# A change to a kernel

A Trainium2 kernel in raw Bass. Each change is traced through the code before it is run; then its result is given, and at the end why.

## The inputs

From the reference program:

~~~python
D_MODEL = 2048
BATCH = 1
SEQ = 1024
DEPTH = 1
DEC_BATCH = 8
DEC_SEQ = 16
PAST_LEN = 2048
CHUNK = 64
D_MIX = D_MODEL
D_GROUP = D_MIX // 4
ATT_HEADS = 8
ATT_DH = D_GROUP // ATT_HEADS
BAND = 8
REL_CLIP = 128
ML_HEADS = 4
ML_DH = D_GROUP // ML_HEADS
CONV_W = 3
S5_GROUP_CH = 16
S5_GROUPS = D_GROUP // S5_GROUP_CH
S5_STATE = 64
NORM_EPS = 1e-6
SPLITS = (D_GROUP,) * 4 + (D_GROUP,) * 5 + (2 * ML_HEADS,) + (D_GROUP,) * 4 + (D_GROUP,) * 2
D_IN = 15 * D_GROUP + 2 * ML_HEADS
kernel_name = "hybrid_streaming_encoder_step"
~~~

The reference program's inputs, by name, type and shape:

~~~text
x_prompt: float32 [1, 1024, 2048]
x_sample: float32 [8, 16, 2048]
cache_attn_k: float32 [1, 8, 512, 8, 64]
cache_attn_v: float32 [1, 8, 512, 8, 64]
state_mlstm_C: float32 [1, 8, 4, 128, 128]
state_mlstm_n: float32 [1, 8, 4, 128]
state_mlstm_m: float32 [1, 8, 4]
state_conv: float32 [1, 8, 2, 512]
state_s5_re: float32 [1, 8, 32, 64]
state_s5_im: float32 [1, 8, 32, 64]
norm_g: float32 [1, 2048]
w_in: float32 [1, 2048, 7688]
w_out: float32 [1, 2048, 2048]
attn_rel_bias: float32 [1, 8, 257]
mlstm_b_if: float32 [1, 8]
conv_w: float32 [1, 3, 512]
s5_A_re: float32 [1, 32, 64]
s5_A_im: float32 [1, 32, 64]
s5_log_dt: float32 [1, 32]
s5_B_re: float32 [1, 32, 64, 16]
s5_B_im: float32 [1, 32, 64, 16]
s5_C_re: float32 [1, 32, 16, 64]
s5_C_im: float32 [1, 32, 16, 64]
s5_D: float32 [1, 512]
s5_w_glu: float32 [1, 512, 512]
s5_b_glu: float32 [1, 512]
final_norm_g: float32 [2048]
~~~

## The kernel

This version passes the check below. Parts that the changes do not touch are left out, as marked.

~~~python
import concourse.bass as bass
from concourse import mybir
from contextlib import ExitStack
D = 2048
NP, NSTR, DT = 1024, 8, 16
NS = NSTR * DT
NT = NP + NS
TT = NT // 128
KT = D // 128
GC = NT // 3
BAND_KEYS = 640
SK = 512 + DT
LC = 8
NCP = NP // LC
NCS = NS // LC
NC = NCP + NCS
EPS = 1e-6
NEG = -1e30
TWO_PI = 6.283185307179586
PI_LO = 3.1415925
def T_SU(i, kind): return i
def T_ATT(i, kind): return 4 + 4 * i + kind
def T_MQ(i, kind): return 20 + i
def T_KV(i, kind): return 24 + 2 * i + kind
def T_S5(i, kind): return 32 + 3 * i + kind
def T_CE(i, kind): return 44 + 2 * i + kind
def T_CF(i, kind): return 52 + 2 * i + kind
NTILES = 60
def encoder_program(nc, x_all, w_in_t, w_gate, w_out_t, g_in, g_out, bias_p, bias_s, b_if, m_init,
# ... lines 30 to 33 left out
    F = mybir.dt.float32
    R = mybir.dt.float32r
    I32 = mybir.dt.int32
    ACT = mybir.ActivationFunctionType
    ALU = mybir.AluOpType
    AX = mybir.AxisListType.X
    ds = bass.ds
    def dram(name, shape):
        return nc.dram_tensor(name, shape, F, kind="Internal").ap()
# ... lines 43 to 47 left out
    with top:
        def sem(name):
            return top.enter_context(nc.semaphore(name))
        def sb(stack, name, shape, dt=F):
            return stack.enter_context(nc.sbuf_tensor(name, shape, dt))
# ... lines 53 to 79 left out
        PW = sb(top, "PW", [128, 2, LC + 1, 16])
        E1 = sb(top, "E1", [128, 2, 16])
        s5k = sb(top, "s5k", [128, 3, 16])
        G = top.enter_context(nc.psum_tensor("G", [128, 3, 512], F))
        X = top.enter_context(nc.psum_tensor("X", [128, 5, 512], F))
# ... lines 85 to 145 left out
        u4 = [sb(st4, f"u4{st}", [128, LC, NC]) for st in (0, 1, 3)]
        AC = sb(st4, "AC", [128, 2, 4, LC, 32])
        VT = sb(st4, "VT", [128, 2, LC, 128])
        T1 = VT[:, :, :, :].rearrange("p r t n -> p (r t n)")[:, 0:NT]
        Kt = sb(st4, "Kt", [128, 2, 4, 32])
        E5 = sb(st4, "E5", [128, 2, 4, NCP + 1])
        XS = sb(st4, "XS", [128, 2, 4, NC])
        u4.insert(2, XS[:, :, :, :].rearrange("p r s n -> p (r s) n"))
        wq = sb(st4, "wq", [128, 2, 4, 32])
        BC = sb(st4, "BC", [128, 2, 2, 4, 32])
# ... lines 156 to 158 left out
        SX = wqf[:, 0:128].rearrange("p (o r s n) -> p o r s n", o=2, r=2, s=4)
        FO = wqf[:, 128:200].rearrange("p (r s n) -> p r s n", r=2, s=4)
# ... lines 161 to 163 left out
        WT = sb(st5, "WT", [128, 4, 128])
# ... lines 165 to 175 left out
        EM = sb(st5m, "EM", [128, 4, 128])
        CT = sb(st5m, "CT", [128, 4, 129])
# ... lines 178 to 251 left out
        s5c = sem("s5c")
# ... lines 253 to 259 left out
        x5_mm = sem("x5_mm")
        u4_in = [sem(f"u4_in{st}") for st in range(4)]
        ca_done = sem("ca_done")
        xs_done = sem("xs_done")
        y5_mm = sem("y5_mm")
        t1_done = sem("t1_done")
# ... lines 266 to 310 left out
        kv_out = sem("kv_out")
        def gemm_segs(step, steps, tiles):
            cuts = steps if isinstance(steps, tuple) else [n * 6 * tiles // steps for n in range(steps + 1)]
            for s in range(cuts[step], cuts[step + 1]):
                yield s // 6, (s % 6) // 3, s % 3
        def tail_segs(a, b):
            for s in range(a, b):
                yield T_CF(0, 0) + s // 6, (s % 6) // 3, s % 3
        def glu_pieces(n):
            return (GLU_AT + n // 2, GLU_AT + n // 2 + n % 2)
        def band(g):
            return max(0, g - 4), min(g + 1, 5)
        def pslot(h, t):
            return (3 + h, 128 * t) if t < 4 else (2, 128 * h)
        def yslot(p):
            return (0, 1, 3, 2)[p]
        def outbank(c, a):
            return G[:, a] if c % 2 == 0 else X[:, a]
        class Chain:
            def __init__(self, eng, on, base=0):
                self.eng, self.on, self.base, self.count = eng, on, base, 0
            def __call__(self, ins):
                self.count += 1
                ins.then_inc(self.on, 1)
                self.eng.wait_ge(self.on, self.base + self.count)
        def rows_of_streams(a):
            return a[:, NP:NT].rearrange("p (b t) -> p b t", b=NSTR)
        def conv_in(eng, e, own, f):
            eng.wait_ge(cv_in, 48 * f + 64)
            own(e.tensor_tensor(cub[:, 2:], cv[:, 1, 0:NP], cv[:, 2, 0:NP], ALU.mult))
            own(e.tensor_tensor(cus[:, :, 2:], rows_of_streams(cv[:, 1]), rows_of_streams(cv[:, 2]), ALU.mult))
        def conv_taps(e, own, f):
            outs = (cy[:, 0:NP], rows_of_streams(cy))
            for j in range(3):
                for o, x in zip(outs, (cub[:, j:j + NP], cus[:, :, j:j + DT])):
                    if j == 0:
                        own(e.tensor_scalar(o, x, cw[:, 0, f:f + 1], None, ALU.mult))
                    else:
                        own(e.scalar_tensor_tensor(o, x, cw[:, j, f:f + 1], o, ALU.mult, ALU.add))
        def conv_z(eng, e, own, f):
            eng.wait_ge(cb_in, 32 * f + 32)
            own(e.tensor_tensor(cy, cy, cv[:, 3], ALU.mult))
        def conv_b(e, f):
            e.tensor_tensor(cy, cy, cv[:, 0], ALU.mult).then_inc(cv_done, 1)
        block = top.enter_context(nc.Block())
        @block.sync
        def _(sp):
            def load_w(T, kh):
                sp.wait_ge(w_split, 2 * T + kh + 1)
                sp.dma_start(wr[:, kh], w_in_t[T, :, 8 * kh:8 * kh + 8, :]).then_inc(wraw[kh], 16)
            def store_u(T, j):
                sp.wait_ge(evac_done, 3 * T + j + 4)
                if isinstance(T, int) and T <= T_SU(3, 0):
                    sp.dma_start(uT[T].rearrange("p (i n) -> p i n", i=LC)[:, :, GC // LC * j:GC // LC * (j + 1)],
                                 ev[:, j].rearrange("p (i n) -> p i n", i=LC)).then_inc(u_stored[j], 16)
                else:
                    sp.dma_start(uT[T, :, GC * j:GC * j + GC], ev[:, j]).then_inc(u_stored[j], 16)
            def gemm(T, kh, j, more=True):
                if j == 0 and more:
                    load_w(T + 1, kh)
                if kh == 1:
                    store_u(T, j)
            def stored(T):
                for j in range(3):
                    sp.wait_ge(u_stored[j], 16 * T + 32)
            def gemms(base, step, steps, tiles, last=False):
                for t, kh, j in gemm_segs(step, steps, tiles):
                    gemm(base + t, kh, j, not (last and t == tiles - 1))
            def load_x(t, s):
                sp.wait_ge(xt_mm, 4 * t + 4)
                sp.dma_start(xin[:, s], x_all[ds(t * 128, 128), :]).then_inc(x_in[s], 16)
# ... lines 382 to 409 left out
            def load_pair(i):
                sp.wait_ge(s_mm, 8 * i + 1)
                stored(4 + 4 * i + 1)
                sp.dma_start(aq[:, :], uT[4 + 4 * i, :, 0:NP]).then_inc(qk_in, 16)
                sp.dma_start(ak[:, :], uT[5 + 4 * i, :, 0:NP]).then_inc(qk_in, 16)
                sp.wait_ge(s_add, 8 * i + 1)
                sp.dma_start(abias[:, :, :], bias_p[ds(2 * i, 2)].rearrange("h p n -> p h n")).then_inc(ab_in, 16)
                stored(4 + 4 * i + 2)
                sp.dma_start(av[:, :], uT[6 + 4 * i, :, 0:NP]).then_inc(v_in, 16)
            def load_keys(b):
                sp.wait_ge(s_mm, 33)
                sp.wait_ge(kt_mm, 4 * b + 4)
                sp.dma_start(kc[:, :, :], k_cache[b].rearrange("(t p) n -> p t n", p=128)).then_inc(kc_in, 16)
# ... lines 423 to 436 left out
            sp.wait_ge(gt_dve, GATE_END)
            sp.wait_ge(s5c, S5_PREP)
            load_pair(0)
            gemms(5, 2, 3, 3)
# ... lines 441 to 450 left out
            for n, dst in enumerate((sq, sk, sv, sz)):
                for i in range(4):
                    sp.dma_start(dst[:, i], uT[T_ATT(i, n), :, NP:NT]).then_inc(ss_in, 16)
            sp.dma_start(sbias[:, :], bias_s).then_inc(ss_in, 16)
            def streams(i, last):
                for s in range(2):
                    b = 2 * i + s
                    sp.wait_ge(so_mm, 2 * b + 2)
                    sp.dma_start(vc[:, :, :], v_cache[b].rearrange("(t p) n -> p t n", p=128)).then_inc(vc_in, 16)
                    if not (last and s == 1):
                        load_keys(b + 1)
                    gemms(24 + 2 * i, s, 2, 2)
# ... lines 463 to 470 left out
            def load_u4(f, st):
                for g in range(4):
                    sp.dma_start(u4[st][32 * g:32 * g + 32, g:LC, :],
                                 uT[f, 32 * st:32 * st + 32].rearrange("p (i n) -> p i n", i=LC)[:, 0:LC - g, :]).then_inc(u4_in[st], 16)
            def load_bc(f):
                sp.dma_start(BC[:, 0], s5_b[:, :, ds(4 * f, 4), :]).then_inc(bc_in, 16)
                sp.dma_start(BC[:, 1], s5_c[:, :, ds(4 * f, 4), :]).then_inc(bc_in, 16)
            def load_s0(f):
                sp.dma_start(s0[:, :, :, :], s5_s0[:, :, ds(4 * f, 4), :]).then_inc(s5_in, 16)
                sp.dma_start(dD, s5_d[:, ds(4 * f, 4), :].rearrange("c s n -> c (s n)")).then_inc(s5_in, 16)
            def s5(f, last):
                sp.wait_ge(t1_done, 3 * f + 3)
                load_u4(f, 2)
                gemms(32 + 3 * f, 0, S5_CUTS[f], 3)
                gemms(32 + 3 * f, 1, S5_CUTS[f], 3)
                for n, (t, kh, j) in enumerate(gemm_segs(2, S5_CUTS[f], 3)):
# ... lines 487 to 492 left out
                    gemm(32 + 3 * f + t, kh, j)
                sp.wait_ge(xs_done, f + 2)
                sp.dma_start(s5_last[:, :, ds(4 * f, 4), :], FO).then_inc(g5_stored, 16)
                if not last:
                    load_s0(f + 1)
                sp.wait_ge(t1_done, 3 * f + 6)
                sp.dma_start(gS5[f], T1).then_inc(g5_stored, 16)
                gemms(32 + 3 * f, 3, S5_CUTS[f], 3)
            load_bc(0)
# ... lines 502 to 506 left out
            sp.wait_ge(g5_stored, 144)
            sp.wait_ge(y5_mm, 12)
            def load_chunk(c, s):
                sp.wait_ge(my_done, c + 1)
                for n, heads in enumerate((uT[20:24], uT[24:31:2], uT[25:32:2])):
                    sp.dma_start(mqkv[:, s, n], heads[:, :, ds(c * 128, 128)].rearrange("h p n -> p h n")).then_inc(mq_in[s], 16)
                sp.dma_start(bc[:, s].rearrange("p k h n -> p (k h) n"),
                             rows[:, :, ds(c * 128, 128)].rearrange("k h n -> (k h) n").unsqueeze(0).broadcast_to([128, 8, 128])).then_inc(mq_in[s], 16)
            def mlstm(i):
                for s in range(2):
                    c = 2 * i + s
                    sp.wait_ge(my_done, c + 2)
                    for n in range(2):
                        sp.dma_start(moz[:, n], uT[32 + n:42 + n:3, :, ds(c * 128, 128)].rearrange("h p n -> p h n")).then_inc(mo_in, 16)
                    load_chunk(c + 1, 1 - s)
                    for u in range(3):
                        gemms(44 + 2 * i, 3 * s + u, 6, 2)
                    sp.wait_ge(my_done, c + 3)
                    sp.dma_start(yT[4:8, :, ds(c * 128, 128)].rearrange("h p n -> p h n"), yb[:, :, :]).then_inc(my_stored, 16)
# ... lines 526 to 528 left out
            def pieces(a, b):
                for T, kh, j in tail_segs(a, b):
                    gemm(T, kh, j, T < NTILES - 1)
# ... lines 532 to 574 left out
            def load_conv(f):
                sp.dma_start(cv[:, 1], uT[T_CE(f, 0)]).then_inc(cv_in, 16)
                stored(T_CF(f, 0))
                sp.dma_start(cv[:, 2], uT[T_CF(f, 0)]).then_inc(cv_in, 16)
                sp.dma_start(cus[:, :, 0:2], conv_buf[f]).then_inc(cv_in, 16)
                sp.dma_start(cv[:, 3], uT[T_CE(f, 1)]).then_inc(cb_in, 16)
            def load_conv_b(f):
                stored(T_CF(f, 1))
                sp.dma_start(cv[:, 0], uT[T_CF(f, 1)]).then_inc(cb_in, 16)
            def store_conv(f):
                sp.wait_ge(cv_done, f + 1)
                sp.dma_start(yT[8 + f], cy).then_inc(cv_out, 16)
                sp.dma_start(conv_p[f], cub[:, NP:NP + 2]).then_inc(cv_out, 16)
                sp.dma_start(conv_s[f], cus[:, :, DT:DT + 2]).then_inc(cv_out, 16)
            def load_out_w(t, c, kh):
                for p in range(4 * kh, 4 * kh + 4):
                    sp.wait_ge(olo_done, 32 * t + 8 * c + p + 1)
                    sp.dma_start(orw[:, p % 4], w_out_t[c, :, 2 * p:2 * p + 2, :]).then_inc(ow_in[p % 4], 16)
            def load_y(t, p):
                sp.wait_ge(ylo_done, 4 * t + p + 1)
                sp.dma_start(yr[:, yslot(p)], yT[4 * p:4 * p + 4, :, t * GC:t * GC + GC].rearrange("k p n -> p k n")).then_inc(y_in[p], 16)
# ... lines 596 to 686 left out
        def _(pe):
            mm = nc.tensor.matmul
            tr = nc.tensor.transpose
            def gemm(T, kh, j, first=False):
# ... lines 691 to 704 left out
                elif j == 2:
                    last.then_inc(half0_mm, 1)
            def gemms(base, step, steps, tiles):
                for t, kh, j in gemm_segs(step, steps, tiles):
                    gemm(base + t, kh, j)
            pe.wait_ge(const_done, 13)
            def xpose(t, s):
                pe.wait_ge(xn_done, t + 1)
                for qd in range(4):
                    pe.wait_ge(h_done, 4 * t + qd + 1)
                    for k in range(4):
                        last = tr(X[:, qd, 128 * k:128 * k + 128],
                                  xin[:, s, 512 * qd + 128 * k:512 * qd + 128 * k + 128], ident[:, :])
                    last.then_inc(xt_mm, 1)
# ... lines 719 to 758 left out
            def attention(i, last_pair):
# ... lines 760 to 765 left out
                for g in range(8):
# ... lines 767 to 779 left out
                    for h in range(2):
                        for t in range(nk):
                            bk, c0 = pslot(h, t)
                            last = tr(X[:, bk, c0:c0 + 128], aS[:, g % 2, h, 128 * t:128 * t + 128], ident[:, :])
                    last.then_inc(tp_mm, 1)
                    for t, kh, j in tg[1:2]:
# ... lines 786 to 848 left out
            for f in range(4):
                gemms(32 + 3 * f, 0, S5_CUTS[f], 3)
                pe.wait_ge(sy_done, 9)
                pe.wait_ge(ab_done, f + 1)
                pe.wait_ge(t1_done, 3 * f + 3)
                for ri in range(2):
                    for hf in range(2):
                        for st in range(4):
                            last = tr(X[:, 2 * ri + hf, 128 * st:128 * st + 128],
                                      AC[:, ri, st, 4 - 4 * hf:8 - 4 * hf].rearrange("p t c -> p (t c)"), ident[:, :])
                        last.then_inc(vt5_mm, 1)
                for st in range(4):
                    for t in range(LC):
                        o = X[32 * (t % 4):32 * (t % 4) + 32, 4, 128 * (t // 4) + 32 * st:128 * (t // 4) + 32 * st + 32]
                        mm(o, AC[:, 0, st, t], BC[:, 1, 0, st], start=True, stop=False)
                        last = mm(o, AC[:, 1, st, t], BC[:, 1, 1, st], start=False, stop=True)
                last.then_inc(k5_mm, 1)
                gemms(32 + 3 * f, 1, S5_CUTS[f], 3)
                pe.wait_ge(vt5_ev, 4 * f + 4)
                pe.wait_ge(k5_ev, f + 1)
                for st in range(4):
                    pe.wait_ge(u4_in[st], 64 * f + 64)
                    for ri in range(2):
                        for hf in range(2):
                            for o, n in ((X[:, ri, 128 * st:128 * st + 128], slice(0, NCP)),
                                         (X[:, 4, XS5 + 64 * ri + 16 * st:XS5 + 64 * ri + 16 * st + NCS], slice(NCP, NC))):
                                last = mm(o, VT[:, ri, 4 * hf + st], u4[st][:, 3 + 4 * hf, n], start=(hf == 0), stop=(hf == 1))
                last.then_inc(x5_mm, 1)
                for bk, (i0, i1) in enumerate(Y5_BANKS):
                    for hf in range(2):
                        a = max(i0, 4 * hf)
                        if a < i1:
                            for st in range(4):
                                last = mm(X[32 * st:32 * st + 32, 2 + bk, NC * (a - i0):NC * (i1 - i0)], Kt[:, hf, st],
                                          u4[st][:, a - 4 * hf:i1 - 4 * hf, :].rearrange("p a n -> p (a n)"), start=(hf == 0), stop=False)
                last.then_inc(toep_mm, 1)
                gemms(32 + 3 * f, 2, S5_CUTS[f], 3)
                pe.wait_ge(ca_done, f + 2)
                pe.wait_ge(xs_done, f + 2)
                for bk, (i0, i1) in enumerate(Y5_BANKS):
                    for i in range(i0, i1):
                        for ri in range(2):
                            for st in range(4):
                                last = mm(X[32 * st:32 * st + 32, 2 + bk, NC * (i - i0):NC * (i - i0) + NC],
                                          AC[:, ri, st, i], XS[:, ri, st, :], start=False, stop=(i == i1 - 1 and ri == 1))
                    last.then_inc(y5_mm, 1)
                gemms(32 + 3 * f, 3, S5_CUTS[f], 3)
            def ml_front(qkv, waits):
                waits()
                for h in range(4):
                    last = tr(X[:, 3, 128 * h:128 * h + 128], qkv[2][:, h], ident[:, :])
                last.then_inc(vn_mm, 1)
                for h in range(4):
                    last = tr(X[:, 4, 128 * h:128 * h + 128], qkv[1][:, h], ident[:, :])
                last.then_inc(kn_mm, 1)
                for h in range(4):
                    last = mm(X[:, 0, 128 * h:128 * h + 128], qkv[1][:, h], qkv[0][:, h], start=True, stop=True)
                last.then_inc(st_mm, 1)
            with pe.Fori(0, 4) as i:
                for s in range(2):
                    c = 2 * i + s
                    def waits():
                        pe.wait_ge(t1_done, 15)
                        pe.wait_ge(mq_in[s], 64 * i + 64)
                        pe.wait_ge(ct_done, c + 1)
                        pe.wait_ge(hn_done, c + 1)
                        pe.wait_ge(my_done, c + 2)
# ... lines 916 to 935 left out
            def waits():
                pe.wait_ge(mq_in[0], 64 * 5)
                pe.wait_ge(ct_done, 9)
                pe.wait_ge(hn_done, 9)
                pe.wait_ge(my_done, 10)
            def pieces(a, b):
                for T, kh, j in tail_segs(a, b):
                    gemm(T, kh, j)
# ... lines 944 to 950 left out
            for h in range(4):
                pe.wait_ge(c_in[h % 2], 16 * (h // 2) + 16)
                if h:
                    pe.wait_ge(cu_done, h)
                for hf in range(2):
                    for b in range(4):
                        last = tr(X[:, hf, 128 * b:128 * b + 128], cnat[:, h % 2, 4 * hf + b], ident[:, :])
                    last.then_inc(ctt_mm, 1)
                pieces(HEAD_AT + 3 * h, HEAD_AT + 3 * h + 1)
# ... lines 960 to 962 left out
                for b in (0, 2, 4, 6, 1, 3, 5, 7):
                    pair = slice(32 * (b // 2), 32 * (b // 2) + 32)
                    mm(o[pair], qm[:, 128 * b + 32 * (b // 2):128 * b + 32 * (b // 2) + 32], ct8[:, b], start=(b % 2 == 0), stop=False)
                mm(o, WT[:, h], vn1[:, h], start=False, stop=True).then_inc(tp_done, 1)
                pe.wait_ge(wkm_done, h + 1)
                for hf in range(2):
                    last = mm(X[:, hf], vn1[:, h, 0:128],
                              wkm[:, 4 * hf:4 * hf + 4].rearrange("p b k -> p (b k)"), start=True, stop=True)
                last.then_inc(cu_mm, 1)
                if h:
# ... lines 973 to 1015 left out
        def _(act):
            fn = nc.scalar.activation
            def evac(T, kh, j, func, scale=1.0):
                if kh == 1:
                    act.wait_ge(bank_full, 3 * T + j + 4)
                    act.wait_ge(u_stored[j], 16 * T + 16)
                    fn(ev[:, j], G[:, j, 0:GC], func, scale=scale).then_inc(evac_done, 1)
            def evacs(base, step, steps, funcs):
                for t, kh, j in gemm_segs(step, steps, len(funcs)):
                    evac(base + t, kh, j, *funcs[t])
            COPY, SILU, SIGM = (ACT.Copy,), (ACT.Silu,), (ACT.Sigmoid,)
            def square(t):
                act.wait_ge(x_in[t % 4], 16 * (t // 4) + 16)
                fn(hlo[:, :, 128 * t:128 * t + 128], xin[:, t % 4].rearrange("p (k n) -> p k n", k=KT), ACT.Square,
                   accum_out=stat[:, 0, t:t + 1]).then_inc(sq_done, 1)
            def root(t):
                act.wait_ge(ms_done, t + 1)
                fn(stat[:, 2, t:t + 1], stat[:, 1, t:t + 1], ACT.Sqrt).then_inc(rms_done, 1)
            def high(t):
                for qd in range(4):
                    act.wait_ge(xt_mm, 4 * t + qd + 17)
                    fn(hhi[:, 4 * qd:4 * qd + 4, 128 * t:128 * t + 128], X[:, qd].rearrange("p (k n) -> p k n", k=4),
                       ACT.Copy).then_inc(hhi_done, 1)
# ... lines 1039 to 1047 left out
            def evac_su(T):
                for j in range(3):
                    act.wait_ge(bank_full, 3 * T + j + 4)
                    act.wait_ge(u_stored[j], 16 * T + 16)
                    fn(ev[:, j].rearrange("p (i n) -> p n i", i=LC), G[:, j, 0:GC].rearrange("p (n i) -> p n i", i=LC),
                       ACT.Copy).then_inc(evac_done, 1)
# ... lines 1054 to 1057 left out
            def evac_tile(T, func):
                for kh in range(2):
                    for j in range(3):
                        evac(T, kh, j, func)
# ... lines 1062 to 1085 left out
            def exps(i, g):
                n = 128 * band(g)[1]
                act.wait_ge(s_max, 8 * i + g + 1)
                for h in range(2):
                    last = fn(aS[:, g % 2, h, 0:n], aS[:, g % 2, h, 0:n], ACT.Exp, bias=ast[:, g % 2, h:h + 1],
                              accum_out=ast[:, g % 2, 2 + h:3 + h])
                last.then_inc(e_done, 1)
            def attention(i, last_pair):
                for src, dst in ((k_cache, k_shift), (v_cache, v_shift)):
                    act.dma_start(dst[ds(2 * i, 2)].rearrange("b r n -> r b n"),
                                  src[ds(2 * i, 2), DT:512, :].rearrange("b r n -> r b n")).then_inc(outs_done, 16)
                act.wait_ge(tp_mm, 9 * i + 2)
                fn(avn[:, :, :].rearrange("p a n -> p (a n)"), X[:, 3:5, :].rearrange("p a n -> p (a n)"), ACT.Copy).then_inc(tp_evac, 1)
                for g in range(8):
                    nk = band(g)[1]
                    T, kh = 8 + 4 * i + g // 2, g % 2
                    func = ACT.Silu if g // 2 == 3 and not last_pair else ACT.Copy
                    if g < 7:
                        exps(i, g + 1)
# ... lines 1105 to 1130 left out
                    fn(sS[:, :], sS[:, :], ACT.Exp, bias=sst[:, 0:1], accum_out=sst[:, 1:2]).then_inc(ss_e, 1)
                    act.wait_ge(pt_mm, b + 1)
                    fn(sPT[:, :], X[:, 2], ACT.Copy).then_inc(pt_ev, 1)
                    fn(sPN[:, :], X[0:DT, 3, 0:128], ACT.Copy).then_inc(pt_ev, 1)
                    scale = (128 ** -0.5, 1.0)[s]
                    evac(24 + 2 * i + s, 1, 0, ACT.Copy, scale)
                    act.wait_ge(so_mm, 2 * b + 4)
                    fn(sO, X[:, 4, 0:128], ACT.Copy).then_inc(pt_ev, 1)
                    evac(24 + 2 * i + s, 1, 1, ACT.Copy, scale)
                    evac(24 + 2 * i + s, 1, 2, ACT.Copy, scale)
            for f in range(4):
                evacs(32 + 3 * f, 0, S5_CUTS[f], [SIGM, SILU, SILU])
                for e in range(4):
                    act.wait_ge(vt5_mm, 4 * f + e + 1)
                    fn(VT[:, e // 2, 4 * (e % 2):4 * (e % 2) + 4].rearrange("p a n -> p (a n)"), X[:, e],
                       ACT.Copy).then_inc(vt5_ev, 1)
                evacs(32 + 3 * f, 1, S5_CUTS[f], [SIGM, SILU, SILU])
                evacs(32 + 3 * f, 2, S5_CUTS[f], [SIGM, SILU, SILU])
                for bk, (i0, i1) in enumerate(Y5_BANKS):
                    act.wait_ge(y5_mm, 3 * f + bk + 1)
                    fn(T1[:, NC * i0:NC * i1], X[:, 2 + bk, 0:NC * (i1 - i0)], ACT.Gelu_apprx_tanh).then_inc(t1_done, 1)
                evacs(32 + 3 * f, 3, S5_CUTS[f], [SIGM, SILU, SILU])
            with act.Fori(0, 4) as i:
                for s in range(2):
                    c = 2 * i + s
                    evacs(44 + 2 * i, 3 * s, 6, [COPY, SILU])
                    act.wait_ge(vn_mm, c + 1)
                    fn(vn1[:, :, 0:128], X[:, 3].rearrange("p (h n) -> p h n", h=4), ACT.Copy).then_inc(vn_done, 1)
                    act.wait_ge(d_done, c + 1)
                    fn(EM[:, :, :], EM[:, :, :], ACT.Exp).then_inc(em_done, 1)
                    for u in (1, 2):
                        evacs(44 + 2 * i, 3 * s + u, 6, [COPY, SILU])
            def pieces(a, b):
                for T, kh, j in tail_segs(a, b):
                    evac(T, kh, j, ACT.Copy)
            pieces(0, 1)
            act.wait_ge(vn_mm, 9)
            fn(vn1[:, :, 0:128], X[:, 3].rearrange("p (h n) -> p h n", h=4), ACT.Copy).then_inc(vn_done, 1)
            act.wait_ge(d_done, 9)
# ... lines 1170 to 1172 left out
            for h in range(4):
                if h:
                    act.wait_ge(tp_done, h)
                for hf in range(2):
                    act.wait_ge(ctt_mm, 2 * h + hf + 1)
                    fn(ct8[:, 4 * hf:4 * hf + 4, 0:128], X[:, hf].rearrange("p (b n) -> p b n", b=4),
                       ACT.Copy).then_inc(ctt_ev, 1)
                pieces(HEAD_AT + 3 * h, HEAD_AT + 3 * h + 3)
# ... lines 1181 to 1189 left out
            def high_y(t, kh):
                for p in (2 * kh, 2 * kh + 1):
                    act.wait_ge(y_in[p], 16 * t + 16)
                    if p < 2:
                        act.wait_ge(ou_mm, 4 * t + 1)
                    else:
                        act.wait_ge(ob_mm, 12 * t + 1)
                    fn(yhi[:, 4 * p:4 * p + 4], yr[:, yslot(p)], ACT.Copy).then_inc(yhi_done, 1)
            def high_w(t, c, kh):
                for p in range(4 * kh, 4 * kh + 4):
                    act.wait_ge(ow_in[p % 4], 16 * (8 * t + 2 * c + kh) + 16)
                    if kh == 0:
                        act.wait_ge(ou_mm, 4 * t + c + 1)
                    else:
                        act.wait_ge(ob_mm, 12 * t + 3 * c + 1)
                    fn(ohi[:, kh, 2 * (p % 4):2 * (p % 4) + 2], orw[:, p % 4], ACT.Copy).then_inc(ohi_done, 1)
            def high(t, c):
                for kh in range(2):
                    if c == 0:
                        high_y(t, kh)
                    high_w(t, c, kh)
# ... lines 1211 to 1229 left out
        def _(dve):
            v = nc.vector
            tt, stt, tsc, cp = v.tensor_tensor, v.scalar_tensor_tensor, v.tensor_scalar, v.tensor_copy
            MUL, ADD, SUB, MAX, MIN = ALU.mult, ALU.add, ALU.subtract, ALU.max, ALU.min
            dve.wait_ge(g_loaded, 16)
            def mean(t):
                dve.wait_ge(sq_done, t + 1)
                tsc(stat[:, 1, t:t + 1], stat[:, 0, t:t + 1], 1.0 / D, EPS, MUL, ADD).then_inc(ms_done, 1)
            def rstd(t):
                dve.wait_ge(rms_done, t + 1)
                v.reciprocal(stat[:, 3, t:t + 1], stat[:, 2, t:t + 1]).then_inc(rstd_done, 1)
            def norm(t):
                dve.wait_ge(rstd_done, t + 1)
                stt(xin[:, t % 4], xin[:, t % 4], stat[:, 3, t:t + 1], gb[:, :], MUL, MUL).then_inc(xn_done, 1)
            def low(t):
                for qd in range(4):
                    dve.wait_ge(hhi_done, 4 * t + qd + 1)
                    sl = (slice(None), slice(4 * qd, 4 * qd + 4), slice(128 * t, 128 * t + 128))
                    tt(hlo[sl], X[:, qd].rearrange("p (k n) -> p k n", k=4), hhi[sl].bitcast(F), SUB).then_inc(h_done, 1)
            for t in range(2):
# ... lines 1250 to 1294 left out
            def per_chunk(out, a, small):
                for sl, n, so in ((slice(0, NP), 128, slice(0, 8)), (slice(NP, NT), DT, slice(8, 16))):
                    g(tt(out[:, sl].rearrange("p (c n) -> p c n", n=n), a[:, sl].rearrange("p (c n) -> p c n", n=n),
                         small[:, so].unsqueeze(2).broadcast_to([4, 8, n]), ADD))
# ... lines 1299 to 1308 left out
            C3 = TWO_PI - C1 - C2
            def reduce_angle(dst, src, whole):
                c5(tsc(smi[:, :], src, 1.0 / TWO_PI, None, MUL))
                c5(cp(whole, smi[:, :]))
                c5(stt(dst, whole, -C1, src, MUL, ADD))
                c5(stt(dst, whole, -C2, dst, MUL, ADD))
                c5(stt(dst, whole, -C3, dst, MUL, ADD))
                c5(tsc(dst, dst, -PI_LO, PI_LO, MAX, MIN))
            def quarter_turn(dst, src):
                c5(tsc(dst, src, -1.0, None, MUL))
                c5(tt(dst, dst, src, MAX))
                return tsc(dst, dst, -1.0, TWO_PI / 4, MUL, ADD)
# ... lines 1321 to 1380 left out
            def normalise(i, g):
                n = 128 * band(g)[1]
                dve.wait_ge(e_done, 8 * i + g + 1)
                v.reciprocal(ast[:, g % 2, 4:6], ast[:, g % 2, 2:4]).then_inc(r_done, 1)
                dve.wait_ge(r_done, 8 * i + g + 1)
                for h in range(2):
                    last = tsc(aS[:, g % 2, h, 0:n], aS[:, g % 2, h, 0:n], ast[:, g % 2, 4 + h:5 + h], None, MUL)
                last.then_inc(p_done, 1)
            def attention(i, last_pair):
                for g in range(8):
# ... lines 1391 to 1399 left out
                    dve.wait_ge(o_mm, 8 * i + g + 1)
                    qs = slice(128 * g, 128 * g + 128)
                    tt(az[:, qs], X[:, 4, 0:128], az[:, qs], MUL).then_inc(y_done, 1)
            add_max(0, 0)
# ... lines 1404 to 1433 left out
            for st in (0, 1, 3):
                for g in range(1, 4):
                    last = v.memset(u4[st][32 * g:32 * g + 32, 0:g, :], 0.0)
            last.then_inc(zero_done, 1)
            dve.wait_ge(zero_done, 2)
            Va = VT[:, 0].rearrange("p (a b) n -> p a b n", a=2)
            Vb = VT[:, 1].rearrange("p (a b) n -> p a b n", a=2)
            We = VT[:, 1, 4:8].rearrange("p (r a) (b n) -> p r (a b) n", r=2, b=2)
            with dve.Fori(0, 4) as f:
                c5 = Chain(dve, s5c, S5_PREP + f * S5_STEPS)
                st4s = ds(4 * f, 4)
                dve.wait_ge(bc_in, 32 * f + 32)
                c5(tsc(BC[:, 1, 1], BC[:, 1, 1], -1.0, None, MUL))
                Bb = [VT[:, 1, 1 + n].rearrange("p (s c) -> p s c", s=4) for n in range(2)]
                w = VT[:, 1, 3].rearrange("p (s c) -> p s c", s=4)
                co_re, co_im = (s5k[:, n, st4s].unsqueeze(2).broadcast_to([128, 4, 32]) for n in (1, 2))
                c5(tt(Bb[0], BC[:, 0, 0], co_re, MUL))
# ... lines 1451 to 1458 left out
                m = 1
                while m < NCP:
                    a, b = slice(1, m + 1), slice(m + 1, 2 * m + 1)
                    mul = [E5[:, n:n + 1, :, m:m + 1].broadcast_to([128, 2, 4, m]) for n in range(2)]
                    w = We[:, :, :, 0:m]
# ... lines 1464 to 1467 left out
                    m *= 2
                dve.wait_ge(t1_done, 3 * f + 3)
                dve.wait_ge(g5_stored, 32 * f + 16)
                for g in range(1, 4):
                    v.memset(u4[2][32 * g:32 * g + 32, 0:g, :], 0.0)
                ACv = [AC[:, n].rearrange("p s t c -> p t s c") for n in range(2)]
                full = [128, LC, 4, 32]
                pw = [[PW[:, n, o:o + LC, st4s].unsqueeze(3).broadcast_to(full) for n in range(2)] for o in range(2)]
                Bx = [x.unsqueeze(1).broadcast_to(full) for x in Bb]
                w = VT[:, 0].rearrange("p t (s c) -> p t s c", s=4)
                c5(tt(ACv[0], pw[0][0], Bx[0], MUL))
                c5(tt(w, pw[0][1], Bx[1], MUL))
# ... lines 1480 to 1484 left out
                dve.wait_ge(k5_mm, f + 1)
                c5(cp(Kt[:, :, :, :].rearrange("p h s c -> p (h s c)"), X[:, 4, 0:256]))
                dve.wait_ge(s5_in, 32 * f + 48)
                tt(Kt[0:32, 0].rearrange("p s c -> p (s c)"), X[0:32, 4, 0:128], dD, ADD).then_inc(k5_ev, 1)
                dve.wait_ge(k5_ev, f + 1)
                Cx = [BC[:, 1, n] for n in range(2)]
                def add_product(out, m, op):
                    for t in range(0, LC, 2):
                        im = PW[:, 1, 1 + t:3 + t, st4s].unsqueeze(3).broadcast_to([128, 2, 4, 32])
                        c5(tt(wq[:, :, :, :], im, Cx[m].unsqueeze(1).broadcast_to([128, 2, 4, 32]), MUL))
                        last = tt(out[:, t:t + 2], out[:, t:t + 2], wq[:, :, :, :], op)
                        if t < LC - 2:
                            c5(last)
                    return last
                c5(tt(ACv[0], pw[1][0], Cx[0].unsqueeze(1).broadcast_to(full), MUL))
                c5(tt(ACv[1], pw[1][0], Cx[1].unsqueeze(1).broadcast_to(full), MUL))
                c5(add_product(ACv[0], 1, ADD))
                add_product(ACv[1], 0, SUB).then_inc(ca_done, 1)
                dve.wait_ge(ca_done, f + 2)
                dve.wait_ge(x5_mm, f + 1)
                Xp = X[:, 0:2, :].rearrange("p r (s n) -> p r s n", s=4)
                Xs = X[:, 4, XS5:XS5 + 128].rearrange("p (r s n) -> p r s n", r=2, s=4)
                Ex = [E5[:, n:n + 1, :, 0:NCP].broadcast_to([128, 2, 4, NCP]) for n in range(2)]
                c5(tt(Va, Xp, Ex[0], MUL))
                c5(tt(Vb, Xp, Ex[1], MUL))
                c5(tt(Va[:, 0], Va[:, 0], Vb[:, 1], SUB))
                c5(tt(Va[:, 1], Va[:, 1], Vb[:, 0], ADD))
                for n in range(2):
                    for st in range(4):
                        r8 = s5k[:, 0, ds(4 * f + st, 1)]
                        c5(v.tensor_tensor_scan(Vb[:, n, st], r8.broadcast_to([128, NCP]), Va[:, n, st], 0.0, MUL, ADD))
                dve.wait_ge(toep_mm, f + 1)
                after = XS[:, :, :, 1:NCP + 1]
                c5(v.memset(XS[:, :, :, 0:1], 0.0))
                c5(tt(after, Vb, Ex[0], MUL))
                c5(tt(Va, Vb, Ex[1], MUL))
                c5(tt(after[:, 0], after[:, 0], Va[:, 1], ADD))
                c5(tt(after[:, 1], after[:, 1], Va[:, 0], SUB))
                c5(cp(FO[:, :, :, 8], XS[:, :, :, NCP]))
                A8 = [PW[:, n:n + 1, LC, st4s].unsqueeze(3).broadcast_to([128, 2, 4, 8]) for n in range(2)]
                c5(cp(XS[:, :, :, NCP:NC:2], s0[:, :, :, :]))
                for step in range(2):
                    src = XS[:, :, :, NCP + step:NC:2]
                    c5(tt(SX[:, 0], src, A8[0], MUL))
                    c5(tt(SX[:, 1], src, A8[1], MUL))
                    c5(tt(SX[:, 0, 0], SX[:, 0, 0], SX[:, 1, 1], SUB))
                    c5(tt(SX[:, 0, 1], SX[:, 0, 1], SX[:, 1, 0], ADD))
                    if step == 0:
                        c5(tt(XS[:, :, :, NCP + 1:NC:2], SX[:, 0], Xs[:, :, :, 0:NCS:2], ADD))
                    else:
                        tt(FO[:, :, :, 0:8], SX[:, 0], Xs[:, :, :, 1:NCS:2], ADD).then_inc(xs_done, 1)
                assert c5.count == S5_STEPS, c5.count
            dve.wait_ge(g5_stored, 144)
            for z in (v.memset(CT[:, :, :], 0.0), v.memset(vn1[:, :, 128:129], 1.0)):
                z.then_inc(zero_done, 1)
            dve.wait_ge(zero_done, 4)
            def ml_gates(c, s, mask):
                for h in range(4):
                    last = stt(EM[:, h], bc[:, s, 0, h], col[:, ds(c, 1), 2, h], mask[:, :], ADD, ADD)
                last.then_inc(d_done, 1)
                tt(q2[:, :, :], mqkv[:, s, 0], bc[:, s, 1], MUL).then_inc(q2_done, 1)
            def ml_mid(c, k_scaled, wt_out, em):
                dve.wait_ge(kn_mm, c + 1)
                kx = X[:, 4].rearrange("p (h n) -> p h n", h=4)
                k_scaled(kx).then_inc(wk_done, 1)
                dve.wait_ge(em_done, c + 1)
                dve.wait_ge(st_mm, c + 1)
                tt(wt_out, em, X[:, 0].rearrange("p (h n) -> p h n", h=4), MUL).then_inc(wt_done, 1)
            def ml_norm(c, d2, h_out):
                P = X[:, 2:4, 0:258].rearrange("p a (h n) -> p a h n", h=2)
                den = d2[:, 0].rearrange("p (a h) -> p a h", a=2)
                inv = d2[:, 1].rearrange("p (a h) -> p a h", a=2)
                floor = col[:, ds(c, 1), 0].rearrange("p o (a h) -> p (o a) h", a=2)
                k = Chain(dve, den_c, 4 * c)
                k(tsc(den, P[:, :, :, 128], -1.0, None, MUL))
                k(tt(den, P[:, :, :, 128], den, MAX))
                k(tt(den, den, floor, MAX))
                k(v.reciprocal(inv, den))
                tt(h_out.rearrange("p (a h) n -> p a h n", a=2), P[:, :, :, 0:128],
                   inv.unsqueeze(3).broadcast_to([128, 2, 2, 128]), MUL).then_inc(hn_done, 1)
# ... lines 1565 to 1597 left out
            def spread_head(h):
                if h:
                    dve.wait_ge(cn_mm, h)
                    dve.wait_ge(tp_done, h)
                cp(ct8[:, :, 128], nin[:, h]).then_inc(ctt_ev, 1)
                cp(qm[:, :].rearrange("p (b n) -> p b n", b=NSTR)[:, :, 0:DT],
                   q2[:, h].rearrange("p (b n) -> p b n", b=NSTR)).then_inc(qm_done, 1)
                tt(wkm[:, :, :], wsk[:, h:h + 1].broadcast_to([128, NSTR, 128]),
                   wsm[:, h].unsqueeze(2).broadcast_to([128, NSTR, 128]), MUL).then_inc(wkm_done, 1)
            for h in range(4):
# ... lines 1608 to 1613 left out
                dve.wait_ge(cu_mm, h + 1)
                for hf in range(2):
                    cs = cnat[:, s, 4 * hf:4 * hf + 4].rearrange("p b k -> p (b k)")
                    last = tt(cs, cs, X[:, hf], ADD)
                last.then_inc(cu_done, 1)
                dve.wait_ge(cn_mm, h + 1)
# ... lines 1620 to 1626 left out
            def glu(f):
                z = gsz[:, f % 2]
                dve.wait_ge(sg_done, 3 * f + 6)
                tt(gsg[:, :], gsg[:, :], gl[:, f], MUL).then_inc(gm_done, 1)
                dve.wait_ge(gm_done, f + 1)
                dve.wait_ge(gz_in[f % 2], 16 * (f // 2) + 16)
                zn = z.rearrange("p (n i) -> p n i", i=LC)
                tt(zn, zn, gsg[:, :].rearrange("p (i n) -> p n i", i=LC), MUL).then_inc(gy_done, 1)
# ... lines 1635 to 1646 left out
            def low_y(t, kh):
                for p in (2 * kh, 2 * kh + 1):
                    dve.wait_ge(yhi_done, 4 * t + p + 1)
                    tt(ylo[:, 4 * p:4 * p + 4], yr[:, yslot(p)], yhi[:, 4 * p:4 * p + 4].bitcast(F), SUB).then_inc(ylo_done, 1)
            def low_w(t, c, kh):
                for p in range(4 * kh, 4 * kh + 4):
                    dve.wait_ge(ohi_done, 32 * t + 8 * c + p + 1)
                    sl = (slice(None), kh, slice(2 * (p % 4), 2 * (p % 4) + 2))
                    tt(olo[sl], orw[:, p % 4], ohi[sl].bitcast(F), SUB).then_inc(olo_done, 1)
            def low(t, c):
                for kh in range(2):
                    if c == 0:
                        low_y(t, kh)
                    low_w(t, c, kh)
# ... lines 1661 to 1667 left out
            for t in range(3):
                for c in range(4):
# ... lines 1670 to 1674 left out
                    for a in range(3):
                        dve.wait_ge(ob_mm, 12 * t + 3 * c + a + 2)
                        cs = slice(512 * c, 512 * c + 512)
                        tt(xo[:, a, cs], outbank(c, a), xo[:, a, cs], ADD).then_inc(xa_done, 1)
                dve.wait_ge(oq_done, 12 * t + 12)
                v.reduce_sum(fst[:, :, 4], fst[:, :, 0:4], AX).then_inc(ms_done, 1)
                dve.wait_ge(ms_done, TT + 2 * t + 1)
                tsc(fst[:, :, 5], fst[:, :, 4], 1.0 / D, EPS, MUL, ADD).then_inc(ms_done, 1)
                dve.wait_ge(rms_done, TT + t + 1)
                v.reciprocal(fst[:, :, 7], fst[:, :, 6]).then_inc(rstd_done, 1)
                dve.wait_ge(rstd_done, TT + t + 1)
                dve.wait_ge(f_stored, 48 * t + 16)
                for a in range(3):
                    stt(fo[:, a], xo[:, a], fst[:, a, 7:8], go[:, :], MUL, MUL).then_inc(f_done, 1)
HEAD_AT, TURN_AT, GLU_AT, CONV_AT, LAST = 3, 15, 22, 28, 48
GATE_ABS, GATE_ROWS, GATE_ARGS, GATE_DSEL, GATE_END = 6, 26, 32, 33, 37
GATE_WINT, GATE_R = 6, 8
S5_CUTS = ((0, 8, 10, 18, 18), (0, 4, 6, 15, 18), (0, 4, 6, 15, 18), (0, 4, 6, 15, 18))
S5_PREP, S5_STEPS = 56, 89
Y5_BANKS = ((0, 3), (3, 6), (6, 8))
XS5 = 288
_OUTS = [("y_all", (NT, D)), ("kv_new", (4, 2, 128, 640)), ("k_shift", (NSTR, 512 - DT, 512)),
         ("v_shift", (NSTR, 512 - DT, 512)), ("c_prompt", (4, 128, 128)), ("n_prompt", (128, 4)),
         ("m_last", (4, 16)), ("c_stream", (4, 128, NSTR, 128)), ("n_stream", (128, 4, NSTR)),
         ("conv_p", (4, 128, 2)), ("conv_s", (4, 128, NSTR, 2)), ("s5_last", (128, 2, 16, 9))]
def kernel(**inputs):
    import numpy as np
    import concourse.bacc as bacc
    from concourse.bass_utils import run_bass_kernel_spmd
    a = {k: np.asarray(v) for k, v in inputs.items()}
    x_all = np.concatenate([a["x_prompt"][0], a["x_sample"].reshape(NS, D)], axis=0)
    w = a["w_in"][0].reshape(KT, 128, -1)
    start = {"aq": 0, "ak": 512, "av": 1024, "az": 1536, "mq": 2048, "mk": 2560, "mv": 3072, "mo": 3584, "mz": 4096,
             "cb": 4616, "cc": 5128, "cx": 5640, "cz": 6152, "su": 6664, "sz": 7176}
    w_in_t = np.zeros((NTILES, 128, KT, 128), np.float32)
    w_gate = w[:, :, 4608:4616].transpose(1, 0, 2)
    for names, tile in ((("su",), T_SU), (("aq", "ak", "av", "az"), T_ATT), (("mq",), T_MQ), (("mk", "mv"), T_KV),
                        (("mo", "mz", "sz"), T_S5), (("cc", "cz"), T_CE), (("cx", "cb"), T_CF)):
        for kind, n in enumerate(names):
            for i in range(4):
                c0 = start[n] + 128 * i
                w_in_t[tile(i, kind)] = w[:, :, c0:c0 + 128].transpose(1, 0, 2)
    w_out_t = a["w_out"][0].reshape(KT, 128, 4, 512).transpose(2, 1, 0, 3)
    rb = a["attn_rel_bias"][0]
# ... lines 1719 to 1724 left out
    def states(x):
        return x.reshape((16, 2, 64) + x.shape[2:]).transpose((1, 2, 0) + tuple(range(3, x.ndim + 1))).reshape((128, 16) + x.shape[2:])
    def spread(x):
        x = x.reshape(16, 2, 64, 16)
        out = np.zeros((2, 64, 16, 32), np.float32)
        out[0, :, :, 0:16] = x[:, 0].transpose(1, 0, 2)
        out[1, :, :, 16:32] = x[:, 1].transpose(1, 0, 2)
        return out.reshape(128, 16, 32)
    def spread_d(x):
        out = np.zeros((32, 16, 32), np.float32)
        out[np.arange(32), :, np.arange(32)] = x.reshape(16, 32).T
        return out
# ... lines 1737 to 1755 left out
    args = [nc.dram_tensor(k, v.shape, mybir.dt.from_np(v.dtype), kind="ExternalInput").ap() for k, v in arrays.items()]
    args += [nc.dram_tensor(k, s, mybir.dt.float32, kind="ExternalOutput").ap() for k, s in _OUTS]
# ... lines 1758 to 1761 left out
    caches = [np.concatenate([r[n].reshape(NSTR, 512 - DT, 8, 64), kv[i, 512:].reshape(NSTR, DT, 8, 64)], axis=1)[None]
              for i, n in enumerate(("k_shift", "v_shift"))]
    s5 = s5.reshape(2, 64, 2, 16, 9).transpose(2, 4, 3, 0, 1).reshape(2, 9, 32, 64)
    return (y[None, :NP], y[NP:].reshape(NSTR, DT, D),
# ... lines 1766 to 1774 left out
~~~

## The check

Each version is built for the chip and then run in the instruction-level simulator with its race detector on. The run must end, and the outputs must be finite and agree with the reference within bounds. A version can fail by a data race, a semaphore race, a deadlock, NaN or inf, wrong values, a read of memory that it has not written, or a refusal by the build. The simulator fills memory that was never written with NaN and refuses most reads of bytes that still belong to an earlier tile.

## Change 1, to the kernel above

~~~diff
--- before.py
+++ after.py
@@ -868,28 +868,33 @@
                 pe.wait_ge(k5_ev, f + 1)
                 for st in range(4):
                     pe.wait_ge(u4_in[st], 64 * f + 64)
-                    for ri in range(2):
+                    for ri in range(2 if st < 3 else 1):
                         for hf in range(2):
-                            for o, n in ((X[:, ri, 128 * st:128 * st + 128], slice(0, NCP)),
-                                         (X[:, 4, XS5 + 64 * ri + 16 * st:XS5 + 64 * ri + 16 * st + NCS], slice(NCP, NC))):
-                                last = mm(o, VT[:, ri, 4 * hf + st], u4[st][:, 3 + 4 * hf, n], start=(hf == 0), stop=(hf == 1))
-                last.then_inc(x5_mm, 1)
-                for bk, (i0, i1) in enumerate(Y5_BANKS):
+                            mm(X[:, ri, NC * st:NC * st + NC] if st < 3 else X[:, 2, 0:NC], VT[:, ri, 4 * hf + st], u4[st][:, 3 + 4 * hf, :],
+                               start=(hf == 0), stop=(hf == 1))
+                for half in range(2):
+                    n = slice(64 * half, 64 + 80 * half)
+                    for hf in range(2):
+                        mm(X[:, half, 3 * NC:3 * NC + n.stop - n.start], VT[:, 1, 4 * hf + 3], u4[3][:, 3 + 4 * hf, n],
+                           start=(hf == 0), stop=(hf == 1))
+                for bk, c0, i0, i1 in Y5_BANKS:
                     for hf in range(2):
                         a = max(i0, 4 * hf)
                         if a < i1:
                             for st in range(4):
-                                last = mm(X[32 * st:32 * st + 32, 2 + bk, NC * (a - i0):NC * (i1 - i0)], Kt[:, hf, st],
+                                last = mm(X[32 * st:32 * st + 32, bk, c0 + NC * (a - i0):c0 + NC * (i1 - i0)], Kt[:, hf, st],
                                           u4[st][:, a - 4 * hf:i1 - 4 * hf, :].rearrange("p a n -> p (a n)"), start=(hf == 0), stop=False)
+                    if bk == 2:
+                        last.then_inc(x5_mm, 1)
                 last.then_inc(toep_mm, 1)
                 gemms(32 + 3 * f, 2, S5_CUTS[f], 3)
                 pe.wait_ge(ca_done, f + 2)
                 pe.wait_ge(xs_done, f + 2)
-                for bk, (i0, i1) in enumerate(Y5_BANKS):
+                for bk, c0, i0, i1 in Y5_BANKS:
                     for i in range(i0, i1):
                         for ri in range(2):
                             for st in range(4):
-                                last = mm(X[32 * st:32 * st + 32, 2 + bk, NC * (i - i0):NC * (i - i0) + NC],
+                                last = mm(X[32 * st:32 * st + 32, bk, c0 + NC * (i - i0):c0 + NC * (i - i0) + NC],
                                           AC[:, ri, st, i], XS[:, ri, st, :], start=False, stop=(i == i1 - 1 and ri == 1))
                     last.then_inc(y5_mm, 1)
                 gemms(32 + 3 * f, 3, S5_CUTS[f], 3)
@@ -1146,9 +1151,9 @@
                        ACT.Copy).then_inc(vt5_ev, 1)
                 evacs(32 + 3 * f, 1, S5_CUTS[f], [SIGM, SILU, SILU])
                 evacs(32 + 3 * f, 2, S5_CUTS[f], [SIGM, SILU, SILU])
-                for bk, (i0, i1) in enumerate(Y5_BANKS):
-                    act.wait_ge(y5_mm, 3 * f + bk + 1)
-                    fn(T1[:, NC * i0:NC * i1], X[:, 2 + bk, 0:NC * (i1 - i0)], ACT.Gelu_apprx_tanh).then_inc(t1_done, 1)
+                for bk, c0, i0, i1 in Y5_BANKS:
+                    act.wait_ge(y5_mm, 3 * f + bk - 1)
+                    fn(T1[:, NC * i0:NC * i1], X[:, bk, c0:c0 + NC * (i1 - i0)], ACT.Gelu_apprx_tanh).then_inc(t1_done, 1)
                 evacs(32 + 3 * f, 3, S5_CUTS[f], [SIGM, SILU, SILU])
             with act.Fori(0, 4) as i:
                 for s in range(2):
@@ -1502,11 +1507,14 @@
                 add_product(ACv[1], 0, SUB).then_inc(ca_done, 1)
                 dve.wait_ge(ca_done, f + 2)
                 dve.wait_ge(x5_mm, f + 1)
-                Xp = X[:, 0:2, :].rearrange("p r (s n) -> p r s n", s=4)
-                Xs = X[:, 4, XS5:XS5 + 128].rearrange("p (r s n) -> p r s n", r=2, s=4)
+                X5 = X[:, 0:2, 0:3 * NC].rearrange("p r (s n) -> p r s n", s=3)
                 Ex = [E5[:, n:n + 1, :, 0:NCP].broadcast_to([128, 2, 4, NCP]) for n in range(2)]
-                c5(tt(Va, Xp, Ex[0], MUL))
-                c5(tt(Vb, Xp, Ex[1], MUL))
+                for V, e in ((Va, Ex[0]), (Vb, Ex[1])):
+                    c5(tt(V[:, :, 0:3], X5[:, :, :, 0:NCP], e[:, :, 0:3], MUL))
+                    c5(tt(V[:, 0, 3], X[:, 2, 0:NCP], e[:, 0, 3], MUL))
+                    for half in range(2):
+                        n = slice(64 * half, 64 * half + 64)
+                        c5(tt(V[:, 1, 3, n], X[:, half, 3 * NC:3 * NC + 64], e[:, 1, 3, n], MUL))
                 c5(tt(Va[:, 0], Va[:, 0], Vb[:, 1], SUB))
                 c5(tt(Va[:, 1], Va[:, 1], Vb[:, 0], ADD))
                 for n in range(2):
@@ -1529,10 +1537,13 @@
                     c5(tt(SX[:, 1], src, A8[1], MUL))
                     c5(tt(SX[:, 0, 0], SX[:, 0, 0], SX[:, 1, 1], SUB))
                     c5(tt(SX[:, 0, 1], SX[:, 0, 1], SX[:, 1, 0], ADD))
+                    dst = XS[:, :, :, NCP + 1:NC:2] if step == 0 else FO[:, :, :, 0:8]
+                    c5(tt(dst[:, 0, 3], SX[:, 0, 0, 3], X[:, 2, NCP + step:NC:2], ADD))
+                    c5(tt(dst[:, 1, 3], SX[:, 0, 1, 3], X[:, 1, 3 * NC + 64 + step:3 * NC + 80:2], ADD))
+                    last = tt(dst[:, :, 0:3], SX[:, 0, :, 0:3], X5[:, :, :, NCP + step:NC:2], ADD)
                     if step == 0:
-                        c5(tt(XS[:, :, :, NCP + 1:NC:2], SX[:, 0], Xs[:, :, :, 0:NCS:2], ADD))
-                    else:
-                        tt(FO[:, :, :, 0:8], SX[:, 0], Xs[:, :, :, 1:NCS:2], ADD).then_inc(xs_done, 1)
+                        c5(last)
+                last.then_inc(xs_done, 1)
                 assert c5.count == S5_STEPS, c5.count
             dve.wait_ge(g5_stored, 144)
             for z in (v.memset(CT[:, :, :], 0.0), v.memset(vn1[:, :, 128:129], 1.0)):
@@ -1690,9 +1701,8 @@
 GATE_ABS, GATE_ROWS, GATE_ARGS, GATE_DSEL, GATE_END = 6, 26, 32, 33, 37
 GATE_WINT, GATE_R = 6, 8
 S5_CUTS = ((0, 8, 10, 18, 18), (0, 4, 6, 15, 18), (0, 4, 6, 15, 18), (0, 4, 6, 15, 18))
-S5_PREP, S5_STEPS = 56, 89
-Y5_BANKS = ((0, 3), (3, 6), (6, 8))
-XS5 = 288
+S5_PREP, S5_STEPS = 56, 99
+Y5_BANKS = ((2, 144, 0, 2), (3, 0, 2, 5), (4, 0, 5, 8))
 _OUTS = [("y_all", (NT, D)), ("kv_new", (4, 2, 128, 640)), ("k_shift", (NSTR, 512 - DT, 512)),
          ("v_shift", (NSTR, 512 - DT, 512)), ("c_prompt", (4, 128, 128)), ("n_prompt", (128, 4)),
          ("m_last", (4, 16)), ("c_stream", (4, 128, NSTR, 128)), ("n_stream", (128, 4, NSTR)),
~~~

### Trace

1. Hunks in order.
- PE x5 block: outputs become 144 columns wide (NC = 128 + 16 = 144). st 0..2 go to `X[:, ri, 144st:144st+144]`. st 3, ri 0 goes to `X[:, 2, 0:144]`. st 3, ri 1 is split over banks 0 and 1 from column 432. `x5_mm` moves into the Toeplitz loop. The Toeplitz and y5 outputs use (bk, c0).
- ACT: the `y5_mm` threshold becomes `3f+bk-1`, and the source becomes `X[:, bk, c0:...]`.
- DVE first hunk: `Xp` and `Xs` are replaced by `X5` plus reads of bank 2 and of column 432 on in banks 0 and 1.
- DVE second hunk: the stream-step adds are split in three, and `xs_done` moves to `last`.
- Constants: `S5_STEPS` becomes 99, `Y5_BANKS` becomes ((2,144,0,2),(3,0,2,5),(4,0,5,8)), and `XS5` is removed.

2. Do the x5 outputs fit their banks? st 0..2 fill columns 0:432 of banks 0 and 1. half 0: n = slice(0,64), output bank 0 columns 432:496. half 1: n = slice(64,144), width 80, output bank 1 columns 432:512. Each output is at most 512 fp32 inside one bank, and its width equals the rhs width.

3. Do the x5 groups spoil each other? Each group is hf 0 (start) followed at once by hf 1 (stop). The Trainium skill, PSUM page, states that a first matmul clears the written-bits over the whole bank in the quadrants it writes but leaves the data. A later group's start therefore meets only finished groups. No two x5 groups are open together in one bank.

4. Toeplitz loop by hand.
- bk 2 (i 0..2): hf 0, a = 0, columns 144:432, start, rhs `u4[st][:, 0:2]` (288 wide). hf 1: a = 4, not below 2, skipped.
- bk 3 (2..5): hf 0, a = 2, columns 0:432, rhs 2:5. hf 1, a = 4, columns 288:432, rhs 0:1.
- bk 4 (5..8): hf 0, a = 5, columns 0:432, rhs 5:8. hf 1, a = 5, columns 0:432, rhs 1:4.
Position i gets the hf 1 term from `u4` index i-4 for i = 4..7, as in the old layout. Each st writes its own quadrant, so the starts are independent. In bank 2 the start clears the bits of columns 0:144, whose group is finished, and the data stays for DVE. The y5 matmuls (start=False) land on columns 144:432 of bank 2 and 0:432 of banks 3 and 4, all with bits set by the Toeplitz writes. Could another start intervene? The only PE work between them is `gemms(..., 2, ...)`; gemm's body is partly left out, and the printed `evac` reads its results from `G`.

5. Are the old readers finished before PE overwrites? Banks 0..3 held the transposes copied by ACT; `pe.wait_ge(vt5_ev, 4 * f + 4)` covers all four, including bank 2, newly written by x5. Bank 4 held the Kt products. `k5_ev` fires on the DVE add, which follows the chained `c5(cp(Kt...))`, and PE waits `k5_ev, f + 1`.

6. Bank 2 collision between PE and DVE. DVE now reads `X[:, 2, 0:NCP]` while the Toeplitz phase runs. The Trainium skill, PSUM page, says disjoint columns of one bank and quadrant still collide, so the order matters. `x5_mm` is attached to the last bk 2 matmul (st 3, hf 0; `last` is unchanged by the skipped hf 1). The Trainium skill, TensorE page, states that matmuls end in program order, so this increment covers all x5 writes and all four bank-2 Toeplitz writes. After `dve.wait_ge(x5_mm, f + 1)` PE writes only banks 3 and 4 of X, and DVE reads only banks 0, 1 and 2. Bank 4 is no longer read there since `Xs` is gone. `x5_mm` still rises once per f (1 at f=0, 4 at f=3). `toep_mm` sits on a different instruction, the last bk 4 matmul.

7. Bank 2 at the y5 phase. PE waits `xs_done, f + 2`. The new DVE reads `X[:, 2, NCP + step:NC:2]` and `X[:, 1, 496+step:512:2]` are each inside `c5`, so they complete before `last` issues, and `last` of step 1 carries `xs_done`. At step 0, `c5(last)` runs; after the loop, `last` is the step-1 instruction, which has only the `xs_done` increment. The y5 writes follow every DVE read of X. ACT reads bank 2 after `y5_mm`, later still.

8. ACT thresholds: bk 2,3,4 give 3f+1, 3f+2, 3f+3, so 1,2,3 at f=0, 4,5,6 at f=1 and 10,11,12 at f=3, equal to the old values. While ACT reads bank 2, PE writes bank 3. T1 columns are 0:288, 288:720 and 720:1152 = NT, with source widths 288, 432 and 432. `t1_done` still rises three times per f, and the next f's transposes wait `t1_done, 3f+3`. T1 aliases VT, which is free after `xs_done`.

9. Chain count. Old 89 had two calls for Va and Vb; these become 2×(1+1+2) = 8, a gain of 6. The stream steps had one chained add; now step 0 has 3 and step 1 has 2, a gain of 4. 89+10 = 99, matching `S5_STEPS`, so the assert and the base `S5_PREP + f * S5_STEPS` agree. The printed wait `sp.wait_ge(s5c, S5_PREP)` is unaffected.

10. Shapes and values on DVE. `Va` is [128, 2, 4, 128]. `V[:, :, 0:3]`, `X5[..., 0:NCP]` and `e[:, :, 0:3]` are all [128,2,3,128]. `V[:, 0, 3]` takes bank 2 columns 0:128 (ri 0, st 3, prompt chunks). `V[:, 1, 3, 0:64]` takes bank 0 columns 432:496 (chunks 0..63). `V[:, 1, 3, 64:128]` takes bank 1 columns 432:496 (chunks 64..127). Stream chunks 128..143 of ri 1, st 3 sit at bank 1 columns 496:512; the step-0 read 496:512:2 and the step-1 read 497:512:2 give 8 elements each. Bank 2 reads 128:144:2 and 129:144:2 also give 8. `dst` is [128,2,4,8] for both steps: `XS` 129:144:2, then `FO[..., 0:8]`. Step 1's `src` reads what the three chained step-0 writes produced. Each new op has one PSUM input, fp32, three free dims at most, and starts at partition 0. Every column read was written in this f.

11. New rhs extent: `u4[st][:, 3 + 4hf, :]` covers rows 3 and 7 at full width. These are the same bytes the two old slices read, ordered by `u4_in[st]`. `u4[3]` in the half loop follows the st 3 wait. `u4[2]` aliases XS; the DVE memset of XS follows `dve.wait_ge(toep_mm, f + 1)`.

12. No fault was found in bank bounds, written-bits, counts or ordering. The riskiest new access is DVE reading bank 2 columns 0:144 beside the Toeplitz accumulator in columns 144:432. It is closed by `if bk == 2: last.then_inc(x5_mm, 1)` before the reads and by `pe.wait_ge(xs_done, f + 2)` after them. The version is expected to pass.

Verdict before the run: it passes the check (chance of passing: 88 in 100).

### Result

The version passed the check. It also gave the right result on a Trainium2 chip.

## Why change 1 passed

A near version failed with a data race:

~~~text
PsumBankConflict: PSUM bank conflict (core 0): DVE READ(X) and the earlier PE WRITE(X) both use PSUM bank 5, partitions 0-31, and nothing orders them: the earlier instruction is PE instruction #6246 and engine DVE is only synchronized with PE instructions through #6245.
Prior Instruction I-5788 :  PE Matmult out=[dt.float32@X_set+1168:[[2560, 32], [1, 288]]] in=[dt.float32@u40_set:[[1152, 128], [1, 288]], dt.float32@Kt_set:[[256, 128], [1, 32]]] start_tensor_calc=True stop_tensor_calc=False tile_size=(128, 32) tile_position=(0, 0) 
[cut]
~~~

From that version to this one:

~~~diff
--- before.py
+++ after.py
@@ -876,7 +876,6 @@
                     n = slice(64 * half, 64 + 80 * half)
                     for hf in range(2):
-                        last = mm(X[:, half, 3 * NC:3 * NC + n.stop - n.start], VT[:, 1, 4 * hf + 3], u4[3][:, 3 + 4 * hf, n],
-                                  start=(hf == 0), stop=(hf == 1))
-                last.then_inc(x5_mm, 1)
+                        mm(X[:, half, 3 * NC:3 * NC + n.stop - n.start], VT[:, 1, 4 * hf + 3], u4[3][:, 3 + 4 * hf, n],
+                           start=(hf == 0), stop=(hf == 1))
                 for bk, c0, i0, i1 in Y5_BANKS:
                     for hf in range(2):
@@ -886,4 +885,6 @@
                                 last = mm(X[32 * st:32 * st + 32, bk, c0 + NC * (a - i0):c0 + NC * (i1 - i0)], Kt[:, hf, st],
                                           u4[st][:, a - 4 * hf:i1 - 4 * hf, :].rearrange("p a n -> p (a n)"), start=(hf == 0), stop=False)
+                    if bk == 2:
+                        last.then_inc(x5_mm, 1)
                 last.then_inc(toep_mm, 1)
                 gemms(32 + 3 * f, 2, S5_CUTS[f], 3)
~~~

The exposed place is `X[:, 2]`, which now holds two things: the st 3, ri 0 result in columns 0:144, read by DVE, and the Toeplitz accumulator in columns 144:432, written by PE. The deciding rule is the one step 6 cites: two engines in one bank and quadrant collide even on disjoint columns.

`if bk == 2: last.then_inc(x5_mm, 1)` keeps it right. `dve.wait_ge(x5_mm, f + 1)` passes only after all four bank-2 Toeplitz matmuls, since matmuls end in program order (step 6). Within `X`, PE then writes `X[:, 3]` and `X[:, 4]`, and re-enters bank 2 only after `pe.wait_ge(xs_done, f + 2)`.

The near version incremented `x5_mm` after the half loop. The message fits this: DVE is synchronized through #6245, and #6246 is the next matmul. That is the first Toeplitz write, with 288 columns, partitions 0-31, `Kt` and `u40`, offset 1168 = 2×512 + 144. The offset puts that write in `X[:, 2]`, so bank 5 is `X[:, 2]`, which fits the three banks of `G` lying before `X`. The DVE instruction is cut; the only DVE line that reads `X[:, 2]` between the `x5_mm` wait and the `toep_mm` wait is `tt(V[:, 0, 3], X[:, 2, 0:NCP], ...)`.

Before the change the early increment also let Toeplitz writes into `X[:, 4]` run, but `Xs` was read only after `toep_mm`.

The trace in hindsight. The forecast was right. Step 6 decided it: it named the bank-2 collision and closed it with the `x5_mm` increment on the last bk 2 matmul, the line the near version lacked. Step 7 closed the later side with `xs_done`.

Step 4 rested on gemm's left-out body for the claim that no other start reaches the open `X` banks, and step 9's base of 89 chain steps includes left-out lines. The pass settles both, and the chip run supports step 4's reading that a start in bank 2 leaves columns 0:144 intact.

To carry over. When a change packs a finished matmul result into a PSUM bank that also takes later matmul writes, check that the semaphore releasing the reader sits after the last PE write to that bank and quadrant that comes before PE waits for the reader, not just after the reader's own columns. Check too that PE waits for the reader before it writes that bank again.
